# A change to a kernel

A Trainium2 kernel in Tile. Each change is traced through the code before it is run; then its result is given, and at the end why.

## The inputs

From the reference program:

~~~python
D_MODEL = 1024
BATCH = 1
SEQ = 256
DEPTH = 2
DEC_BATCH = 1
DEC_SEQ = 512
PAST_LEN = 128
N_HEADS = 8
N_KV_HEADS = 2
HEAD_DIM = 128
GROUP = N_HEADS // N_KV_HEADS
ATTN_W = N_HEADS * HEAD_DIM
KV_W = N_KV_HEADS * HEAD_DIM
Q_BLOCK = 128
ROPE_THETA = 10000.0
ROPE_AXIS_DIM = HEAD_DIM // 2
GRID_W = 64
D_CONV = 1024
CONV_K = 31
N_BRANCH = 2
D_FF = -(-8 * D_MODEL // (3 * 256)) * 256
EPS = 1e-6
D_IN = ATTN_W + 2 * KV_W + 2 * D_CONV + N_BRANCH * D_MODEL
kernel_name = "hybrid_conv_axial_gqa_encoder"
_drawn_inputs = setup_inputs
def setup_inputs(seed: int = 0) -> dict:
    key = jax.random.key(seed)
    ks = jax.random.split(key, 20)
    f32 = jnp.float32
    def nrm(k, shape, scale):
        return jax.random.normal(k, shape, f32) * scale
    def gain(k, shape):
        return 1.0 + 0.02 * jax.random.normal(k, shape, f32)
    return {
        "x_prompt": nrm(ks[0], (BATCH, SEQ, D_MODEL), 1.0),
        "x_sample": nrm(ks[1], (DEC_BATCH, DEC_SEQ, D_MODEL), 1.0),
        "g_mix": gain(ks[2], (DEPTH, D_MODEL)),
        "w_in": nrm(ks[3], (DEPTH, D_MODEL, D_IN), D_MODEL ** -0.5),
        "g_q": gain(ks[4], (DEPTH, HEAD_DIM)),
        "g_k": gain(ks[5], (DEPTH, HEAD_DIM)),
        "w_dw": nrm(ks[6], (DEPTH, CONV_K, D_CONV), CONV_K ** -0.5),
        "b_dw": nrm(ks[7], (DEPTH, D_CONV), 0.02),
        "ln_g": gain(ks[8], (DEPTH, D_CONV)),
        "ln_b": nrm(ks[9], (DEPTH, D_CONV), 0.02),
        "w_pw": nrm(ks[10], (DEPTH, D_CONV, D_MODEL), D_CONV ** -0.5),
        "b_gate": nrm(ks[11], (DEPTH, N_BRANCH * D_MODEL), 0.02),
        "w_out": nrm(ks[12], (DEPTH, D_MODEL, D_MODEL), D_MODEL ** -0.5),
        "g_ffn": gain(ks[13], (DEPTH, D_MODEL)),
        "w_gu": nrm(ks[14], (DEPTH, D_MODEL, 2 * D_FF), D_MODEL ** -0.5),
        "w_down": nrm(ks[15], (DEPTH, D_FF, D_MODEL), D_FF ** -0.5),
        "g_final": gain(ks[16], (D_MODEL,)),
    }
def setup_inputs(seed=0):
    import zlib
    import numpy as np
    out = dict(_drawn_inputs(seed))
    spreads = {}
    factors = {'g_mix': 4.723,
     'g_q': 8.0,
     'g_k': 8.0,
     'b_dw': 2.964,
     'ln_g': 4.964,
     'ln_b': 5.701,
     'b_gate': 8.0,
     'g_ffn': 2.757,
     'g_final': 2.861}
    for name, (base, spread) in spreads.items():
        noise = np.random.default_rng([zlib.crc32(name.encode()), seed]).standard_normal(out[name].shape)
        drawn = base * np.exp(spread * noise) if base else spread * noise
        out[name] = __import__('jax').numpy.asarray(drawn.astype(out[name].dtype))
    for name, factor in factors.items():
        out[name] = (out[name] * factor).astype(out[name].dtype)
    return out
~~~

## The kernel

This version passes the check below. Parts that the changes do not touch are left out, as marked.

~~~python
import heapq
from collections import deque
from contextlib import ExitStack
import numpy as np
import concourse.bacc as bacc
import concourse.bass as bass
import concourse.tile as tile
from concourse import mybir
from concourse.bass_utils import run_bass_kernel_spmd
from concourse.masks import make_identity
F32 = mybir.dt.float32
F32R = mybir.dt.float32r
# ... lines 13 to 16 left out
P = 128
D = 1024
KC = D // P
NP, NS = 256, 512
T = NP + NS
NT = T // P
L = 2
H, KV, HD = 8, 2, 128
GROUP = H // KV
CK = 31
PAD = CK // 2
DFF = 2816
NFF = DFF // P
EPS = 1e-6
GRID_W = 64
# ... lines 32 to 37 stand in the diff
V_GMIX, V_GFFN, V_GFIN, V_BDW, V_LNG, V_LNB, V_BGATE, V_WDW = 0, 8, 16, 24, 32, 40, 48, 64
VEC = V_WDW + CK * KC
W_QB, W_KB, W_VB = 0, H * HD, H * HD + KV * HD
W_U = W_VB + KV * HD
class Clock:
    def __init__(self):
        self.now = 0.0
        self.heap = []
        self.seq = 0
        self.dve = 0.0
        self.chains = [deque() for _ in range(3)]
        self.turn = 0
        self.waiting = deque()
        self.pump = lambda: None
    def at(self, dt, fn):
        heapq.heappush(self.heap, (self.now + dt, self.seq, fn))
        self.seq += 1
    def later(self, dt, fn):
        once = Once(fn)
        self.at(dt, once)
# ... lines 58 to 64 left out
    def tap(self):
        for c in self.chains[:2]:
            if not c and self.waiting:
                c.extend(self.waiting.popleft())
# ... lines 69 to 78 left out
    def force(self, y):
        while (y.normed is None or y.normed.fn is not None) and (self.heap or self.left()):
            if not self.tap():
                t, _, fn = heapq.heappop(self.heap)
                self.now = max(self.now, t)
                fn()
    def drain(self):
        while self.heap or self.left():
            while self.heap:
                t, _, fn = heapq.heappop(self.heap)
# ... lines 89 to 94 left out
class Vector:
    def __init__(self, engine, clock):
        self.engine, self.clock = engine, clock
# ... lines 98 to 106 left out
class Once:
    def __init__(self, fn):
        self.fn = fn
# ... lines 110 to 115 left out
class Ready:
    def need(self, p):
        pass
def trunk(tc, x_in, x_tok, w_a, w_qkv, w_pw, w_out, w_gu, w_down, vecs, gqk, rope, y_out):
    nc = tc.nc
    clock = Clock()
    vector = Vector(nc.vector, clock)
    with ExitStack() as ctx:
        cst = ctx.enter_context(tc.tile_pool(name="cst", bufs=1))
        wpool = ctx.enter_context(tc.tile_pool(name="wpool", bufs=1))
# ... lines 126 to 133 left out
            return upool.tile([P, CONV_N], dtype, name=name, tag="U", bufs=N_U)
        def U(name, dtype=F32):
            return UC(name, dtype)[:, :T]
        def Z(name, n=ZP):
            return wpool.tile([P, n], F32, name=name, tag="z", bufs=N_Z)
        def HT(name, dtype=F32, n=512):
            return upool.tile([P, n], dtype, name=name, tag="H", bufs=N_H)
        def XP(name, shape=(P, D), dtype=F32):
            return wpool.tile(list(shape), dtype, name=name, tag="xp", bufs=N_XP)
        def X(name, j):
            return XP(name)[:, :T] if j < N_XP else U(name)
        def PS(name):
            return psum.tile([P, 512], F32, name=name, tag="s", bufs=8)
        def S(name, n):
            return spool.tile([P, n], F32, name=name, tag="small", bufs=24)
        def vcol(l, base, j):
            return vec[:, l * VEC + base + j: l * VEC + base + j + 1]
        def mm(out, lhsT, rhs, start, stop, us=None):
            nc.tensor.matmul(out, lhsT, rhs, start=start, stop=stop)
            clock.now += us or out.shape[-1] / 2400.0
        def turn(out, in_):
            nc.tensor.transpose(out, in_, ident)
            clock.now += 0.109
        def act(out, in_, func=AF.Copy, **kw):
            nc.scalar.activation(out, in_, func, **kw)
        def sub_lo(engine, lo, x, hi):
            engine.tensor_tensor(lo, x, hi.bitcast(F32), op=ALU.subtract)
# ... lines 161 to 209 stand in the diff
                return w.out
# ... lines 211 to 217 stand in the diff
            def __getitem__(self, i):
                return weights.get(self.srcs[i])
            def free(self, *idx):
                for i in idx or range(len(self.srcs)):
                    weights.free(self.srcs[i])
        class Stream:
            def __init__(self):
# ... lines 225 to 233 stand in the diff
                        return False
                    self.ws = self.blocks[self.n][0]
                    self.gen = self.blocks[self.n][1](self.ws)
                    self.n += 1
                start = clock.now
                try:
                    next(self.gen)
                except StopIteration:
                    self.gen = None
                    self.ws.free()
                self.work += clock.now - start
                clock.tick()
                return True
            def run(self, end, stop=None):
                while self.work < end:
                    if stop is not None and self.done(stop):
                        return
                    if not self.step():
                        return
            def done(self, key):
                i = self.index[key]
                return self.n > i + 1 or (self.n == i + 1 and self.gen is None)
            def until(self, key):
                while not self.done(key):
                    self.step()
        weights = Weights()
        stream = Stream()
        clock.pump = weights.pump
        PASSES = ((0, 0), (0, 1), (1, 0))
        class Wide:
            def __init__(self, name):
                self.name, self.t = name, {}
            def cols(self, k, b, s):
                n = SPLITS[s][1]
                if s not in self.t:
                    self.t[s] = [wpool.tile([P, KC * n], F32R, name=f"{self.name}{v}{s}", tag=f"Q{s}", bufs=2)
                                 for v in "hl"]
                return self.t[s][b][:, k * n:(k + 1) * n]
            def cut(self, k, b, i):
                s, e = (0, i) if i < 2 else (1, i - 2)
# ... lines 274 to 283 stand in the diff
                for p, (a, b) in enumerate(PASSES):
                    mm(ps[:, :n], w[a][:, k * P:(k + 1) * P], hT.cols(k, b, s),
                       k == 0 and p == 0, k == KC - 1 and p == 2)
                if k % per == per - 1 and k < KC - 1:
                    yield
            yield
            return ps
        def proj_two(ws, hT, s, names):
            t0, n = SPLITS[s]
            ps = [PS(name) for name in names]
            for k in range(KC):
                for w, o in zip(ws, ps):
                    for p, (a, b) in enumerate(PASSES):
                        mm(o[:, :n], w[a][:, k * P:(k + 1) * P], hT.cols(k, b, s),
                           k == 0 and p == 0, k == KC - 1 and p == 2)
                if k % 2 and k < KC - 1:
                    yield
            yield
            return ps
        def proj_b(ws, hT, i, name):
            ps = PS(name)
            for k in range(KC):
                wk = slice((k % 4) * 256, (k % 4 + 1) * 256)
                for p, (a, b) in enumerate(PASSES):
                    mm(ps[:, :256], hT.cut(k, b, i), ws[k // 4][a][:, wk],
                       k == 0 and p == 0, k == KC - 1 and p == 2)
                if k == 3:
                    yield
# ... lines 312 to 320 stand in the diff
                t0, n = self.parts[p]
                sl = slice(t0, t0 + n)
                if j == 0:
                    act(self.ss[:, sl], self.x[j][:, sl], AF.Square)
                else:
                    sq = HT(f"{self.name}sq{j}_{p}")[:, :n]
                    if pool:
                        nc.gpsimd.tensor_tensor(sq, self.x[j][:, sl], self.x[j][:, sl], op=ALU.mult)
                    else:
                        act(sq, self.x[j][:, sl], AF.Square)
                    for f in self.jobs[p]:
                        f()
                    engine = nc.gpsimd if p and j in ADD_POOL else vector
                    self.jobs[p].append(Once(lambda: engine.tensor_tensor(
                        self.ss[:, sl], self.ss[:, sl], sq, op=ALU.add)))
                if j == KC - 1:
                    clock.at(N_ACC, self.jobs[p][-1])
                    self.finish(p)
            def finish(self, p):
                t0, n = self.parts[p]
                m = n // P
                vs, rb = S(f"{self.name}vs{p}", m), HT(f"{self.name}rb{p}")[:, :n]
                rstd = []
                def var():
                    ps = PS(f"{self.name}var{p}")
                    for i in range(m):
                        mm(ps[:, 2 * i:2 * i + 2], self.ss[:, t0 + i * P:t0 + (i + 1) * P], ones[:, 0:2], True, True, 0.1)
                    vector.tensor_copy(vs, ps[:, :2 * m].rearrange("p (i c) -> p i c", c=2)[:, :, 0])
                    rsqrt(vs, vs, 1.0, EPS)
                def spread():
                    vector.tensor_copy(rb.rearrange("p (i c) -> p i c", c=P),
                                       vs.rearrange("p (i c) -> p i c", c=1).broadcast_to([P, m, P]))
                def flip():
# ... lines 354 to 377 stand in the diff
                if getattr(y, which) is None:
                    setattr(y, which, Wide(name))
                h = getattr(y, which)
                act(h.cols(j, 0, p), t)
                return lambda: sub_lo(nc.gpsimd if j % 4 in LO_POOL[p] else vector, h.cols(j, 1, p), t, h.cols(j, 0, p))
            return out
        def layer_blocks(l):
# ... lines 385 to 391 stand in the diff
            y.nm = nm
            def tables():
                y.tabs = []
                gqk_sb = HT(nm("gqk"))
                rope_sb = XP(nm("rope"), (P, 2, 512))
                nc.sync.dma_start(gqk_sb, gqk)
                nc.sync.dma_start(rope_sb, rope.rearrange("a p c -> p a c"))
                clock.at(3.0, lambda: table_products(gqk_sb, rope_sb))
            def table_products(gqk_sb, rope_sb):
                for w in range(2):
# ... lines 402 to 406 left out
                    nc.gpsimd.tensor_tensor(tab[:, 0], cosb, gb, op=ALU.mult)
                    for a in range(2):
                        for f in range(2):
                            d0, s0 = a * 64 + f * 32, a * 64 + (1 - f) * 32
                            gs = g[:, s0:s0 + 32].rearrange("p (o c) -> p o c", o=1).broadcast_to([P, 4, 32])
                            nc.gpsimd.tensor_tensor(tab[:, 1, :, d0:d0 + 32], sinb[:, :, d0:d0 + 32], gs, op=ALU.mult)
                    y.tabs.append(tab)
            y.tables = tables
            def rope_body(w, name, done):
                def body(ws):
# ... lines 417 to 421 left out
                    def rotate(i, ps):
                        pos = i if i < 2 else i - 2
                        tt = HT(f"{name}t{i}")
                        raw, t2 = tt[:, 0:256], tt[:, 256:512]
# ... lines 426 to 450 left out
                    def flip(h):
                        def f():
                            for job in pre:
                                job()
                            hi, lo = outs[h] = (U(f"{name}Thi{h}", F32R), U(f"{name}Tlo{h}", F32R))
                            tps, sls = [], [slice(b * 384, (b + 1) * 384) for b in range(2)]
                            for b in range(2):
                                tps.append(PS(f"{name}T{h}_{b}")[:, :384])
                                for i in range(3):
                                    turn(tps[b][:, i * P:(i + 1) * P],
                                         holders[b][:, i * 256 + h * HD:i * 256 + (h + 1) * HD])
                            for b in range(2):
                                act(hi[:, sls[b]], tps[b])
                            for b in range(2):
                                sub_lo(vector, lo[:, sls[b]], tps[b], hi[:, sls[b]])
# ... lines 466 to 482 left out
            def set_q(g):
                def done(outs, rr, f):
                    y.q[g], y.srq[g] = (outs, f), rr
                return done
            def v_body(ws):
                y.v = [(U(nm(f"vhi{h}"), F32R), U(nm(f"vlo{h}"), F32R)) for h in range(KV)]
                for i in range(NT):
                    y.norm.need(0 if i < 2 else 1)
                    ps = yield from proj_b(ws, y.hT, i, nm(f"v{i}"))
                    sl = slice(i * P, (i + 1) * P)
# ... lines 493 to 496 left out
            def conv(j, z):
# ... lines 498 to 502 left out
                    def f():
                        vector.scalar_tensor_tensor(y.y[j], z[:, k:k + CONV_N], wcol(k), y.y[j],
                                                    op0=ALU.mult, op1=ALU.add)
# ... lines 506 to 510 left out
                def add():
                    if y.ysum is None:
                        y.ysum = XP(nm("ysum"))[:, :CONV_N]
                        nc.gpsimd.tensor_copy(y.ysum, y.y[j])
                    else:
                        nc.gpsimd.tensor_tensor(y.ysum, y.ysum, y.y[j], op=ALU.add)
                    y.convs += 1
                    if y.convs == KC:
                        clock.at(LN_AFTER, lambda: channel_norm(y))
                taps = [tap(k) for k in range(1, CK - 1)] + [last]
                clock.waiting.append([first] + taps)
            def ag_half(j, ws, w0, s, part):
# ... lines 523 to 533 left out
                if l in TWO_AG and (j, s) == (0, 0):
                    pg, pa = yield from proj_two([ws[w0], ws[w0 + 1]], y.hT, s, [nm(f"ug{j}_{s}"), nm(f"ua{j}_{s}")])
                    act(sg[:, t0:t0 + n], pg[:, :n])
                else:
                    pg = yield from proj_a(ws[w0], y.hT, s, nm(f"ug{j}_{s}"))
# ... lines 539 to 553 left out
            def ag_body(*js):
                def body(ws):
                    parts = [{} for _ in js]
# ... lines 557 to 562 left out
            def gl_body(idx):
                def body(ws):
# ... lines 565 to 567 left out
                    for s, (t0, n) in enumerate(SPLITS):
                        pg = yield from proj_a(ws[0], y.hT, s, nm(f"gl{idx}_{s}"))
# ... lines 570 to 580 left out
            for b in FILL:
                kind, _, n = b.partition(":")
# ... lines 583 to 590 left out
                else:
                    g = {"k": 0, "v": 1, "q": 2 + n}[kind]
                    body = {"k": lambda: rope_body(1, nm("k"), set_k), "v": lambda: v_body,
                            "q": lambda: rope_body(0, nm(f"q{n}"), set_q(n))}[kind]()
                    stream.add([key], nm(f"wqkv{g}"), [w_qkv[l, g, k] for k in range(2)], body)
            def pw_gate(j, mj, gj, pcs, t0, n):
                sl = slice(t0, t0 + n)
                def gate():
# ... lines 599 to 604 left out
                    hi, lo = y.mT[-1]
# ... lines 606 to 608 left out
            def pw_body(*js):
                def body(ws):
# ... lines 611 to 615 left out
                    pcs, parts = {}, {}
                    for s in range(2):
                        if s == 0 and len(js) > 1:
                            two = yield from proj_two([ws[e] for e in range(2)], y.zT, s, [nm(f"c{j}_{s}") for j in js])
                            pcs.update({(j, s): ps for j, ps in zip(js, two)})
                            continue
                        for e, j in enumerate(js):
# ... lines 623 to 625 left out
                            if s == (0 if apart else 1):
                                parts[j] = U(nm(f"mj{j}")), U(nm(f"gj{j}"))
                                nc.sync.dma_start(parts[j][1], g_dram[l][j])
                                nc.sync.dma_start(parts[j][0], m_dram[l][j])
                            pcs[j, s] = yield from proj_a(ws[e], y.zT, s, nm(f"c{j}_{s}"))
                            if s == 1:
                                ws.free(e)
                            if apart:
                                pw_gate(j, *parts[j], [(s, pcs.pop((j, s)))], *SPLITS[s])
                            elif s == 1:
                                pw_gate(j, *parts[j], [(r, pcs.pop((j, r))) for r in range(2)], 0, T)
# ... lines 637 to 642 stand in the diff
                        for f in y.gates:
                            f()
# ... lines 645 to 655 stand in the diff
                            if s == 1:
                                ws.free(e)
# ... lines 658 to 694 stand in the diff
                def body(ws):
                    parts = LAST if last and l == L - 1 else SPLITS
                    norm = None
                    if last and l < L - 1:
                        nxt = layers[l + 1]
                        norm = nxt.norm = Norm(nxt.nm("n1"), y.xs, lambda j: vcol(l + 1, V_GMIX, j), parts,
                                               split_into(nxt, "hT", nxt.nm("h1")))
                    elif last:
                        norm = Norm("nf", y.xs, lambda j: vcol(l, V_GFIN, j), parts, give, place=True)
                    end = len(parts) - 1
                    chunks = range(2 * len(cs))
                    order = [(chunks, j, p) for j in range(KC) for p in range(len(parts))]
                    if last:
                        order = [(es, j, p) for p in range(len(parts))
                                 for es in ((chunks,) if p and l == L - 1 else (chunks[:2], chunks[2:])) for j in range(KC)]
                    for es, j, p in order:
                        t0, n = parts[p]
                        ps = PS(nm(f"d{cs[0] + es[0]}_{j}_{p}"))
                        for e in es:
                            for q, (a, b) in enumerate(PASSES):
                                mm(ps[:, :n], ws[e][a][:, j * P:(j + 1) * P], y.acts[cs[0] + e][b][:, t0:t0 + n],
                                   e == es[0] and q == 0, e == es[-1] and q == 2)
                        yield
                        xs = y.xs[j][:, t0:t0 + n]
                        vector.tensor_tensor(xs, ps[:, :n], xs, op=ALU.add)
                        if p == end and j == KC - 1:
                            ws.free(*es)
                        if not last or es[-1] != chunks[-1]:
                            continue
                        norm.add(j, p)
                        if l < L - 1 and p == end:
                            nc.sync.dma_start(x_dram[j], y.xs[j])
                    for c in cs:
                        y.acts.pop(c), y.acts.pop(c + 1)
                return body
            def give(j, p, t):
                t0, n = LAST[p]
# ... lines 732 to 739 stand in the diff
            add_gu(0, 1)
            for c in range(2, NFF, 2):
                add_gu(c)
                if c < NFF - 2:
                    add_down(c - 2)
                add_gu(c + 1)
            add_down(NFF - 4, NFF - 2)
            return y
        def sigmoids(y):
            for i, (_, f) in enumerate(y.sig):
                f(SIG_FIRST + SIG_EACH * i)
            y.sig.clear()
        def flush(y):
            if len(y.sig) >= SIG_MAX or (any(ag for ag, _ in y.sig) and clock.left() < SIG_LEFT):
                sigmoids(y)
        def attention(y):
            l, nm = y.l, y.nm
            probs, pairs, jobs, outs = {}, {}, {}, []
# ... lines 758 to 788 left out
            def flip(n):
# ... lines 790 to 793 left out
                hi, lo = pairs[n // 2]
# ... lines 795 to 806 left out
            def values(m):
# ... lines 808 to 811 left out
                hi, lo = pairs.pop(m)
# ... lines 813 to 826 left out
                def out():
                    vector.tensor_tensor(mh, av[:, :256], y.sga[h][:, ts], op=ALU.mult)
                    nc.sync.dma_start(m_dram[l][h][:, ts], mh)
                    if t == 4:
                        y.m_done += 1
# ... lines 832 to 863 left out
        YO = (0, ZOFF[1] - PAD)
# ... lines 865 to 881 left out
                def add():
                    if j:
                        a, b = sqs[0][:, :CONV_N], sqs.pop()[:, :CONV_N]
                        vector.tensor_tensor(a, a, b, op=ALU.add)
                    if j == KC - 1:
                        clock.at(VAR_AFTER, variance)
                def f():
                    for s, (t0, n) in enumerate(SPLITS):
                        sl = slice(YO[s], YO[s] + n)
                        vector.tensor_tensor(ys[j][:, sl], ys[j][:, sl], mean[s][:, :n], op=ALU.subtract)
                    clock.at(0.5, square)
# ... lines 893 to 914 left out
            def scale(j):
                def f():
                    for s, (t0, n) in enumerate(SPLITS):
                        sl = slice(YO[s], YO[s] + n)
                        vector.tensor_tensor(ys[j][:, sl], ys[j][:, sl], rstd[s][:, :n], op=ALU.mult)
                    if j in SILU_AT:
                        clock.at(0.5, lambda: silus(j))
                return f
# ... lines 923 to 931 left out
        def split_z(y):
            def part(j, s):
                n = SPLITS[s][1]
                src = y.y[j][:, YO[s]:YO[s] + n]
                hi, lo = y.zT.cols(j, 0, s), y.zT.cols(j, 1, s)
                act(hi, src)
                sub_lo(nc.gpsimd if j % 2 else vector, lo, src, hi)
# ... lines 939 to 969 left out
        y.norm, y.hT = Ready(), Wide("L0_h1")
# ... lines 971 to 977 left out
        def turned(ps, s, j, tiles):
            t0, n = SPLITS[s]
# ... lines 980 to 991 left out
        weights.next = 1e9
# ... lines 993 to 995 left out
        banks = {j: PS(f"xT0_{j}") for j in range(0, KC, 2)}
# ... lines 997 to 999 left out
        for j, ps in banks.items():
# ... lines 1001 to 1013 left out
        stream.step()
        stream.step()
        for j in range(KC):
            ps = PS(f"xT1_{j}")
            turned(ps, 1, j, range(4))
            taken(ps, 1, j)
            if j == 3:
                stream.step()
        weights.next = 0.0
        for y in layers:
            clock.at(TABLES_AT if y.l else 1.0, y.tables)
            for b in FILL[:BEFORE]:
                stream.until((y.l, b))
                flush(y)
            attention(y)
            stream.until((y.l, f"down:{NFF - 2}"))
        clock.drain()
FILL = ["ag2", "k", "q:0", "gl:0", "ag:4", "ag:2", "ag:3", "gl:8", "v", "gl:9", "gl:1", "q:1", "ag:5", "ag:6",
        "gl:10", "gl:2", "q:2", "ag:7", "gl:3", "gl:14", "gl:12", "gl:4", "gl:11", "q:3", "gl:5", "gl:13", "gl:7",
# ... lines 1033 to 1039 stand in the diff
FILL_US = 6.3
LATE_US = 3.7
PW_MAX = 10
PW_START = 3.0
ZS_AT = 2.3
ZS_STEP = 0.6
# ... lines 1046 to 1051 left out
W_STEP = 2.9
# ... lines 1053 to 1063 left out
ADD_POOL = (1, 3, 5)
N_ACC = 0.8
N_STEPS = ((1.2, 1.0), (2.8, 0.8), (3.4, 1.0), (3.5, 1.2))
N_EACH = (0.5, 0.8)
N_Z = 3
N_H = 6
N_U = 24
N_WS = 4
N_WH = 8
N_XP = 6
def _rope_tables():
    half = HD // 4
# ... lines 1076 to 1114 left out
        "w_gu": _tile_a(i["w_gu"]),
# ... lines 1116 to 1131 left out
~~~

## The check

Each version is built for the chip and then run in the instruction-level simulator with its race detector on. The run must end, and the outputs must be finite and agree with the reference within bounds. A version can fail by a data race, a semaphore race, a deadlock, NaN or inf, wrong values, a read of memory that it has not written, or a refusal by the build. The simulator fills memory that was never written with NaN and refuses most reads of bytes that still belong to an earlier tile. Tile gives a tile its slot at its first write; tiles of one tag take their slots in the order in which the code first writes them, while other ready work may be reordered; a deadlock over slots is found when the kernel is built.

## Change 1, to the kernel above

~~~diff
--- before.py
+++ after.py
@@ -32,6 +32,9 @@
 THETA = 10000.0
 SPLITS = ((0, NP), (NP, NS))
 LAST = ((0, 512), (512, 256))
+HN = T // 2
+HALVES = ((0, HN), (HN, HN))
+KH = KC // 2
 ZP = PAD + NP + PAD + NS + PAD
 ZOFF = (PAD, PAD + NP + PAD)
 CONV_N = ZP - 2 * PAD
@@ -161,49 +164,103 @@
         def rsqrt(out, in_, scale, eps):
             nc.gpsimd.tensor_scalar(in_, in_, scale, eps, op0=ALU.mult, op1=ALU.add)
             nc.gpsimd.tensor_tensor(out, in_, nhalf[:, :in_.shape[-1]], op=ALU.pow)
-        class Source:
+        class Stage:
             def __init__(self, name, src):
-                self.name, self.src, self.stage, self.out, self.live = name, src, None, None, False
+                self.name, self.src, self.tile = name, src, None
             def load(self):
-                self.stage = wpool.tile([P, 1024], F32, name="st_" + self.name, tag="ws", bufs=N_WS)
-                nc.sync.dma_start(self.stage, self.src)
-            def split(self, engines):
+                self.tile = wpool.tile([P, 1024], F32, name="st_" + self.name, tag="ws", bufs=N_WS)
+                nc.sync.dma_start(self.tile, self.src)
+        class Unit:
+            size, step, last = 2, 2, 1
+            def __init__(self, name, stages):
+                self.name, self.stages, self.out, self.live = name, stages, None, False
+            def make(self, engines):
                 hi = wpool.tile([P, 1024], F32R, name="hi_" + self.name, tag="wh", bufs=N_WH)
                 lo = wpool.tile([P, 1024], F32R, name="lo_" + self.name, tag="wh", bufs=N_WH)
-                act(hi, self.stage)
+                stage = self.stages[0].tile
+                act(hi, stage)
                 n = 1024 // len(engines)
                 for i, e in enumerate(engines):
                     sl = slice(i * n, (i + 1) * n)
-                    sub_lo(e, lo[:, sl], self.stage[:, sl], hi[:, sl])
+                    sub_lo(e, lo[:, sl], stage[:, sl], hi[:, sl])
                 self.out = (hi, lo)
+        class Quarter(Unit):
+            size, step = 1, 1
+            def __init__(self, name, quad, m, last):
+                super().__init__(f"{name}m{m}", quad.stages)
+                self.quad, self.m, self.last = quad, m, last
+            def make(self, engines):
+                src = self.quad.operand(self.m)
+                both = wpool.tile([P, 1024], F32R, name="wq_" + self.name, tag="wh", bufs=N_WH)
+                hi, lo = both[:, :512], both[:, 512:]
+                act(hi, src)
+                sub_lo(engines[0], lo, src, hi)
+                self.out = (hi, lo)
+        class Quad:
+            def __init__(self, name, stages, cut):
+                self.name, self.stages, self.cut, self.sums = name, stages, cut, {}
+            def total(self, i):
+                if i not in self.sums:
+                    b = lambda r, c: self.cut(self.stages, r, c)
+                    x, z = {1: lambda: (b(1, 2), b(1, 1)), 2: lambda: (b(2, 2), self.total(1)),
+                            3: lambda: (b(2, 2), b(1, 2)), 4: lambda: (b(2, 1), self.total(2))}[i]()
+                    t = HT(f"T{i}_{self.name}")
+                    vector.tensor_tensor(t, x, z, op=ALU.subtract)
+                    self.sums[i] = t
+                return self.sums[i]
+            def operand(self, m):
+                return {1: lambda: self.cut(self.stages, 1, 1), 2: lambda: self.cut(self.stages, 2, 1),
+                        3: lambda: self.cut(self.stages, 2, 2), 4: lambda: self.total(4), 5: lambda: self.total(1),
+                        6: lambda: self.total(2), 7: lambda: self.total(3)}[m]()
         class Weights:
             def __init__(self):
-                self.all, self.loaded, self.ready, self.live, self.next = [], 0, 0, 0, 0.0
+                self.all, self.stages = [], []
+                self.loaded, self.staged, self.ready, self.live, self.next = 0, 0, 0, 0, 0.0
             def add(self, name, srcs):
-                new = [Source(f"{name}_{i}", src) for i, src in enumerate(srcs)]
+                new = []
+                for i, src in enumerate(srcs):
+                    stage = Stage(f"{name}_{i}", src)
+                    self.stages.append(stage)
+                    new.append(Unit(f"{name}_{i}", [stage]))
+                self.all.extend(new)
+                return new
+            def add_quads(self, name, pairs, cut, order):
+                quads = []
+                for i, srcs in enumerate(pairs):
+                    stages = [Stage(f"{name}_{2 * i + j}", src) for j, src in enumerate(srcs)]
+                    self.stages.extend(stages)
+                    quads.append(Quad(f"{name}_{i}", stages, cut))
+                new = [Quarter(f"{name}_{e}", quads[e], m, 2 * (e not in [q for _, q in order[n + 1:]]))
+                       for n, (m, e) in enumerate(order)]
                 self.all.extend(new)
                 return new
             def load(self):
-                if self.loaded < len(self.all) and self.loaded - self.ready < N_WS:
-                    self.all[self.loaded].load()
+                if self.loaded < len(self.stages) and self.staged < N_WS:
+                    self.stages[self.loaded].load()
                     self.loaded += 1
+                    self.staged += 1
                     return True
                 return False
+            def here(self, w):
+                return all(stage.tile is not None for stage in w.stages)
             def split(self, engines=(nc.gpsimd,)):
-                while self.loaded <= self.ready:
-                    self.load()
                 w = self.all[self.ready]
-                assert self.live < N_WH // 2
-                self.live += 1
+                while not self.here(w):
+                    assert self.load()
+                assert self.live + w.size <= N_WH
+                self.live += w.size
                 w.live = True
-                w.split(engines)
+                w.make(engines)
+                self.staged -= w.last
                 self.ready += 1
-                self.next = max(self.next, clock.now + W_STEP)
+                self.next = max(self.next, clock.now + W_STEP * w.step / 2)
             def pump(self):
                 while self.load():
                     pass
-                if self.ready < self.loaded and clock.now >= self.next and self.live < N_WH // 2:
-                    self.split()
+                if self.ready < len(self.all) and clock.now >= self.next:
+                    w = self.all[self.ready]
+                    if self.here(w) and self.live + w.size <= N_WH:
+                        self.split()
             def get(self, w):
                 while w.out is None:
                     self.split()
@@ -211,7 +268,7 @@
             def free(self, w):
                 if w.live:
                     w.live = False
-                    self.live -= 1
+                    self.live -= w.size
         class Handle:
             def __init__(self, srcs):
                 self.srcs = srcs
@@ -225,9 +282,11 @@
                 self.blocks, self.index = [], {}
                 self.n, self.gen, self.ws, self.work = 0, None, None, 0.0
             def add(self, keys, name, srcs, body):
+                self.put(keys, weights.add(name, srcs), body)
+            def put(self, keys, units, body):
                 for key in keys:
                     self.index[key] = len(self.blocks)
-                self.blocks.append((Handle(weights.add(name, srcs)), body))
+                self.blocks.append((Handle(units), body))
             def step(self):
                 if self.gen is None:
                     if self.n >= len(self.blocks):
@@ -274,10 +333,46 @@
                 return self.cols(k, b, s)[:, e * P:(e + 1) * P]
         class Chunks(list):
             def cols(self, k, b, s):
-                t0, n = SPLITS[s]
+                t0, n = HALVES[s]
                 return self[k][b][:, t0:t0 + n]
-        def proj_a(w, hT, s, name):
-            t0, n = SPLITS[s]
+        class Seven:
+            ROOM = (("Q1", KC * 512), ("Q1", KC * 512), ("Q0", KC * 256), ("Q0", KC * 256))
+            def __init__(self, name):
+                self.name, self.piece, self.free, self.n = name, {}, [], 0
+            def cols(self, m, k, b):
+                if (m, k, b) not in self.piece:
+                    if not self.free:
+                        if self.n < len(self.ROOM):
+                            tag, n = self.ROOM[self.n]
+                            t = wpool.tile([P, n], F32R, name=f"{self.name}_{self.n}", tag=tag, bufs=2)
+                        else:
+                            t, n = U(f"{self.name}_{self.n}", F32R), T
+                        self.n += 1
+                        self.free = [t[:, i * HN:(i + 1) * HN] for i in range(n // HN)]
+                    self.piece[m, k, b] = self.free.pop(0)
+                return self.piece[m, k, b]
+        def seven(ws, order, h, ready, name, done):
+            banks = {}
+            for n, (m, e) in enumerate(order):
+                ready(m)
+                w = ws[n]
+                at = {2: 1, 3: 5}.get(m, m)
+                if at == m:
+                    banks[e, m] = PS(f"{name}{e}m{m}")
+                ps = banks[e, at][:, :HN]
+                for k in range(KH):
+                    for p, (a, b) in enumerate(PASSES):
+                        nc.tensor.matmul(ps, w[a][:, k * P:(k + 1) * P], h.cols(m, k, b),
+                                         start=at == m and k == 0 and p == 0, stop=k == KH - 1 and p == 2,
+                                         skip_group_check=at != m)
+                        clock.now += HN / 2400.0
+                    if k == 1:
+                        yield
+                ws.free(n)
+                done(m, e, banks)
+                yield
+        def proj_a(w, hT, s, name, parts=SPLITS):
+            t0, n = parts[s]
             ps = PS(name)
             per = 4 if s == 0 else 2
             for k in range(KC):
@@ -312,9 +407,12 @@
             yield
             return ps
         class Norm:
-            def __init__(self, name, x, gain, parts, out, place=False):
+            def __init__(self, name, x, gain, parts, out, place=False, to=None, order=None, more=None):
                 self.name, self.x, self.gain, self.parts, self.out = name, x, gain, parts, out
-                self.place = place
+                self.place, self.to = place, to
+                self.order = order or [range(KC)] * len(parts)
+                self.more = more or [[] for _ in parts]
+                self.marks = {}
                 self.ss = U(name + "ss")
                 self.jobs = [[] for _ in parts]
             def add(self, j, p, pool=False):
@@ -354,24 +452,30 @@
                     rstd.append(PS(f"{self.name}R{p}"))
                     for i in range(m):
                         turn(rstd[0][:, i * P:(i + 1) * P], rb[:, i * P:(i + 1) * P])
-                def scale(j):
+                def scale(i):
                     def f():
-                        if j < KC:
-                            t = self.x[j][:, t0:t0 + n] if self.place else HT(f"{self.name}t{j}_{p}")[:, :n]
+                        if i < KC:
+                            j = self.order[p][i]
+                            t = (self.to(j, p) if self.to else self.x[j][:, t0:t0 + n] if self.place
+                                 else HT(f"{self.name}t{j}_{p}")[:, :n])
                             vector.scalar_tensor_tensor(t, self.x[j][:, t0:t0 + n], self.gain(j), rstd[0][:, :n],
                                                         op0=ALU.mult, op1=ALU.mult)
                             last.append(self.out(j, p, t))
-                        if j:
-                            last[j - 1]()
+                        if i:
+                            last[i - 1]()
                     return f
                 last = []
                 e = n / 512.0
                 steps = list(zip(N_STEPS, (var, spread, flip)))
                 steps += [((N_STEPS[3][0] + N_EACH[0] * j, N_STEPS[3][1] + N_EACH[1] * j), scale(j)) for j in range(KC + 1)]
+                for i, f in enumerate(self.more[p]):
+                    j = KC + 1 + i
+                    steps.append(((N_STEPS[3][0] + N_EACH[0] * j, N_STEPS[3][1] + N_EACH[1] * j), f))
                 for dt, f in steps:
                     self.jobs[p].append(clock.later(dt[0] + dt[1] * e, f))
-            def need(self, p):
-                for f in self.jobs[p]:
+            def need(self, p, more=None):
+                jobs = self.jobs[p]
+                for f in jobs if more is None else jobs[:len(jobs) - len(self.more[p]) + more]:
                     f()
         def split_into(y, which, name):
             def out(j, p, t):
@@ -385,7 +489,7 @@
             y = Layer()
             y.l, y.hT, y.norm, y.gated = l, None, None, set()
             y.q, y.srq, y.sga, y.y, y.ysum, y.sig, y.convs = {}, {}, {}, {}, None, [], 0
-            y.mT, y.xs, y.h2, y.norm2, y.acts, y.silu = Chunks(), [], None, None, {}, {}
+            y.mT, y.xs, y.h2, y.norm2, y.acts, y.silu, y.up = Chunks(), [], None, None, {}, {}, {}
             y.z_live, y.h_free, y.m_done, y.silus, y.split = 0, 0, 0, 0, 0
             y.gates, y.zs, y.zT, y.normed = [], [], Wide(f"L{l}_zs"), None
             nm = lambda s: f"L{l}_{s}"
@@ -637,6 +741,42 @@
                 return body
             for js in ((0, 1),) + tuple((j,) for j in range(2, KC)):
                 stream.add([(l, f"pw:{j}") for j in js], nm(f"wpw{js[0]}"), [w_pw[l, j] for j in js], pw_body(*js))
+            def ffn_norm():
+                y.h2 = Seven(nm("h2"))
+                raw, tot = {}, {}
+                def to(j, p):
+                    k, half = j % KH, j // KH
+                    if (k, p) not in raw:
+                        raw[k, p] = U(nm(f"hr{k}_{p}"))
+                    return raw[k, p][:, half * HN:(half + 1) * HN]
+                def cut(m, k, t, engine):
+                    hi, lo = y.h2.cols(m, k, 0), y.h2.cols(m, k, 1)
+                    act(hi, t)
+                    return lambda: sub_lo(engine, lo, t, hi)
+                def out(j, p, t):
+                    k = j % KH
+                    if p == 0:
+                        return cut(1 if j < KH else 2, k, t, nc.gpsimd if j % 2 else vector)
+                    if j >= KH:
+                        return cut(4, k, t, nc.gpsimd)
+                    if k % 2 == 0:
+                        tot[k] = tot[k + 1] = U(nm(f"hs{k}"))
+                    s = part(k)
+                    vector.tensor_tensor(s, t, to(k + KH, 1), op=ALU.add)
+                    return cut(5, k, s, vector if k == 3 else nc.gpsimd)
+                def part(k):
+                    return tot[k][:, (k % 2) * HN:(k % 2 + 1) * HN]
+                def more(m, k):
+                    def f():
+                        a11, a12, a21, s = to(k, 0), to(k + KH, 0), to(k, 1), part(k)
+                        d, x, z = {6: (s, s, a11), 7: (a21, a11, a21), 3: (a12, a12, s)}[m]
+                        vector.tensor_tensor(d, x, z, op=ALU.subtract)
+                        low = cut(m, k, d, vector if k % 2 else nc.gpsimd)
+                        clock.at(0.3, low) if not k % 2 else low()
+                    return f
+                return Norm(nm("n2"), y.xs, lambda j: vcol(l, V_GFFN, j), HALVES, out, to=to,
+                            order=[range(KC), [*range(KH, KC), *range(KH)]],
+                            more=[[], [more(m, k) for m in (6, 7, 3) for k in range(KH)]])
             def out_body(*js):
                 def body(ws):
                     if js[0] == 0:
@@ -645,11 +785,10 @@
                         for j in range(KC):
                             y.xs.append(X(nm(f"x{j}"), j))
                             nc.sync.dma_start(y.xs[j], x_in[j] if l == 0 else x_dram[j])
-                        y.norm2 = Norm(nm("n2"), y.xs, lambda j: vcol(l, V_GFFN, j), SPLITS,
-                                       split_into(y, "h2", nm("h2")))
-                    for s, (t0, n) in enumerate(SPLITS):
+                        y.norm2 = ffn_norm()
+                    for s, (t0, n) in enumerate(HALVES):
                         for e, j in enumerate(js):
-                            ps = yield from proj_a(ws[e], y.mT, s, nm(f"o{j}_{s}"))
+                            ps = yield from proj_a(ws[e], y.mT, s, nm(f"o{j}_{s}"), HALVES)
                             xs = y.xs[j][:, t0:t0 + n]
                             vector.tensor_tensor(xs, ps[:, :n], xs, op=ALU.add)
                             y.norm2.add(j, s)
@@ -658,37 +797,59 @@
                 return body
             for js in tuple((j,) for j in range(KC - 2)) + ((KC - 2, KC - 1),):
                 stream.add([(l, f"out:{j}") for j in js], nm(f"wo{js[0]}"), [w_out[l, j] for j in js], out_body(*js))
-            def gu_half(c, ws, w0, s):
-                if s == 0:
-                    y.silu[c] = U(nm(f"silu{c}"))
-                t = y.silu[c]
-                t0, n = SPLITS[s]
-                sl = slice(t0, t0 + n)
-                y.norm2.need(s)
-                if c == 0 and s in TWO_GU:
-                    pg, pu = yield from proj_two([ws[w0], ws[w0 + 1]], y.h2, s, [nm(f"fg{c}_{s}"), nm(f"fu{c}_{s}")])
-                    act(t[:, sl], pg[:, :n], AF.Silu)
-                    if s == 1:
-                        ws.free(w0)
-                else:
-                    pg = yield from proj_a(ws[w0], y.h2, s, nm(f"fg{c}_{s}"))
-                    act(t[:, sl], pg[:, :n], AF.Silu)
-                    if s == 1:
-                        ws.free(w0)
-                    pu = yield from proj_a(ws[w0 + 1], y.h2, s, nm(f"fu{c}_{s}"))
-                vector.tensor_tensor(t[:, sl], pu[:, :n], t[:, sl], op=ALU.mult)
-                if s == 1:
-                    ws.free(w0 + 1)
+            def gu_cut(stages, r, c):
+                return stages[c - 1].tile[:, (r - 1) * 512:r * 512]
+            def gu_body(order, *cs):
+                tmp = {}
+                def ready(m):
+                    if m in (1, 2):
+                        y.norm2.need(0)
+                    else:
+                        y.norm2.need(1, {4: 0, 5: 0, 6: KH, 7: 2 * KH, 3: 3 * KH}[m])
+                def done(m, e, banks):
+                    c = cs[e]
+                    bank = lambda i: banks[e, i][:, :HN]
+                    first, second = slice(0, HN), slice(HN, T)
+                    if m == 1:
+                        z = Z(nm(f"fz{c}"))
+                        tmp[e] = z[:, :HN], z[:, HN:T]
+                        act(tmp[e][0], bank(1))
+                    elif m == 2:
+                        if c not in y.silu:
+                            y.silu[c] = U(nm(f"silu{c}"))
+                        act(y.silu[c][:, first], bank(1), AF.Silu)
+                    elif m == 6:
+                        m1, u2 = tmp[e]
+                        vector.tensor_tensor(u2, bank(6), m1, op=ALU.add)
+                    elif m == 7:
+                        if c not in y.silu:
+                            y.silu[c] = U(nm(f"silu{c}"))
+                        g = y.silu[c]
+                        up = y.up[c] = (U if e else Z)(nm(f"fu{c}"))[:, :T]
+                        u3, u2 = tmp[e]
+                        vector.tensor_tensor(u3, bank(7), u2, op=ALU.add)
+                        vector.tensor_tensor(up[:, second], bank(5), u3, op=ALU.add)
+                        vector.tensor_tensor(g[:, second], bank(4), u3, op=ALU.add)
+                        def half():
+                            act(g[:, second], g[:, second], AF.Silu)
+                            clock.at(0.6, lambda: vector.tensor_tensor(
+                                g[:, second], g[:, second], up[:, second], op=ALU.mult))
+                        clock.at(1.6, half)
+                    elif m == 3:
+                        finish(c, e, bank)
+                def finish(c, e, bank):
+                    first = slice(0, HN)
+                    g, up = y.silu.pop(c), y.up.pop(c)
                     hi, lo = U(nm(f"acthi{c}"), F32R), U(nm(f"actlo{c}"), F32R)
-                    act(hi, t)
-                    sub_lo(vector, lo, t, hi)
+                    vector.tensor_tensor(up[:, first], bank(5), tmp[e][1], op=ALU.add)
+                    vector.tensor_tensor(g[:, first], g[:, first], up[:, first], op=ALU.mult)
                     y.acts[c] = (hi, lo)
-                    y.silu.pop(c)
-            def gu_body(*cs):
+                    def parts():
+                        act(hi, g)
+                        clock.at(1.0, lambda: sub_lo(vector, lo, g, hi))
+                    clock.at(1.5, parts)
                 def body(ws):
-                    for s in range(2):
-                        for e, c in enumerate(cs):
-                            yield from gu_half(c, ws, 2 * e, s)
+                    yield from seven(ws, order, y.h2, ready, nm(f"f{cs[0]}"), done)
                 return body
             def down_body(*cs):
                 last = cs[-1] == NFF - 2
@@ -732,8 +893,12 @@
                 nc.sync.dma_start(y_out[j, :, t0:t0 + n], t)
                 return lambda: None
             def add_gu(*cs):
-                stream.add([(l, f"gu:{c}") for c in cs], nm(f"wgu{cs[0]}"),
-                           [w_gu[l, b + c] for c in cs for b in (0, NFF)], gu_body(*cs))
+                order = [(m, e) for m in (1, 4, 5, 6, 7, 2, 3) for e in range(1)]
+                if len(cs) > 1:
+                    order = [(m, e) for m in (1, 2, 4, 5, 6, 7, 3) for e in range(len(cs))]
+                units = weights.add_quads(nm(f"wgu{cs[0]}"), [[w_gu[l, b + c] for b in (0, NFF)] for c in cs],
+                                          gu_cut, order)
+                stream.put([(l, f"gu:{c}") for c in cs], units, gu_body(order, *cs))
             def add_down(*cs):
                 stream.add([(l, f"down:{c}") for c in cs], nm(f"wd{cs[0]}"), [w_down[l, c + e] for c in cs for e in range(2)],
                            down_body(*cs))
@@ -1033,7 +1198,6 @@
         "gl:15", "gl:6"]
 SILU_AT = (5, 7)
 TWO_AG = (1,)
-TWO_GU = (1,)
 BEFORE = 7
 SIG_MAX = 3
 SIG_LEFT = 25
~~~

### Trace

1. The diff, hunk by hunk.
- Constants: `HN` = 384, `HALVES`, `KH` = 4.
- `Source` becomes `Stage`, `Unit`, `Quarter` and `Quad`. Tags are `ws` (4 slots), `wh` (8) and `H` for the weight sums.
- `Weights` counts stages apart from units. `free` subtracts `w.size`, and `Stream.put` is new.
- `Chunks.cols` uses `HALVES`. `Seven` carves pieces of 384 columns out of `Q1`, `Q0` and `U` tiles, and `seven` runs the products into PSUM tag `s`.
- `proj_a` takes `parts`. `Norm` takes `to`, `order` and `more`, and `need` can stop early.
- `ffn_norm` replaces the split into `h2`, and `out_body` runs on `HALVES`.
- `gu_body`, `finish` and `add_gu` replace `gu_half`. `TWO_GU` goes.

2. Is the algebra right? Let A be activations (token half, k half) and B be weights, with `gu_cut(stages, r, c)` giving k half r of gate (c=1) or up (c=2). `total` gives T1 = B12−B11, T2 = B22−T1, T3 = B22−B12 and total 4 = B21−T2. The activations are S1 = A21+A22 (m5), S2 = S1−A11 (m6), S3 = A11−A21 (m7) and S4 = A12−S2 (m3). Gate first is M1+M2 and up first is M1+M6+M5+M3. Gate second is M1+M6+M7+M4, with the sign folded into total 4, and up second is M1+M6+M7+M5. `done` and `finish` form exactly these.

3. PSUM: `at = {2: 1, 3: 5}` makes M2 add onto bank 1 and M3 onto bank 5. `start` is true only for `at == m and k == 0 and p == 0`. Each bank holds a single tile of 384 fp32 (1536 of 2048 bytes), so no other group clears its bits, which is the rule the Trainium skill's PSUM page gives. `done(1)` reads bank 1 before M2 adds; that page allows a synchronised read of a partial sum, and Tile orders it. Closed.

4. Does the early M1 copy survive? `tmp[e][0]` holds M1 and `tmp[e][1]` holds U2. At m = 7, `u3, u2 = tmp[e]` overwrites the M1 half after m = 6 has read it. `finish` adds `tmp[e][1]` = U2 to bank 5 (M5+M3), which is right.

5. Slots of `wh`: a `Quarter` has size 1 and takes one tile of 1024, with hi and lo as its halves; a `Unit` has size 2 and takes two. `live + size <= 8` matches `N_WH`. Stages: `last` is 2 on the last quarter of a quad and 0 before. A pair needs 4 stages, equal to `N_WS`. Closed.

6. Slots of `U` in the first pair: `Seven` makes 56 pieces. `ROOM` gives 10+10+5+5 = 30, and the other 26 take 13 `U` tiles. Before m3 the live tiles are 2 of x, 8 `hr`, 2 `hs`, 9 of `Seven` and 2 `silu`, or 23. The four `hr{k}_1` end with m7's cuts, and four more `Seven` tiles follow. That gives 23, then 24 with `fu1`, equal to `N_U`. No cycle appears.

7. Are all lo pieces written before the products read them? `more` ends with `clock.at(0.3, low) if not k % 2 else low()`. For even k the job writes only hi and queues the lo write for 0.3 later. `need` runs the job, not the queued `low`. The question is whether `low` is emitted before the matmul with b = 1 in `PASSES`.

8. Times, with 0 at `finish(1)`, reached when the last out block ends. n = 384, so e = 0.75. Scale 0 is at 3.5+0.9 = 4.4, and each step adds 0.5+0.6 = 1.1. Job i of `more` is at 4.4+1.1·(9+i):
- m6: i = 0..3, at 14.3 to 17.6.
- m7: i = 4..7, first at 18.7.
- m3: i = 8..11, first at 23.1.

9. The stream: one product is 12 matmuls of 384/2400 = 0.16, so 1.92, with a `yield` after k = 1 and one after `done`. Ticks therefore come every 0.96. The p = 1 `var` adds 3·0.1 and `flip` adds 3·0.109, together 0.627. The p = 0 versions ran earlier, since `finish(0)` was 7.68 of matmuls before. `order` for a pair is (1, 2, 4, 5, 6, 7, 3), two products each.

10. m6 starts at 8·1.92+0.627 = 15.987. Its k = 0 job (14.3) runs at tick 15.027, `low` falls due at 15.327, and tick 15.987 emits it before the product. k = 2 is forced by `need`; its `low` falls due 0.3 later and is emitted at the tick after k = 1, before k = 2 is read. Closed.

11. m7 starts at 10·1.92+0.627 = 19.827. Its k = 0 job (18.7) runs at tick 18.867, and `low`, due at 19.167, is emitted at tick 19.827. Closed, but the margin has shrunk: jobs advance 4.4 per operand and products 3.84.

12. m3 starts at 12·1.92+0.627 = 23.667. Its k = 0 job is due at 23.1, while the ticks are 22.707 and 23.667. It runs at 23.667 at the earliest, or is forced by `ready(3)` at that same time. `at` pushes `self.now + dt`, so `low` is due at 23.967. No further tick comes before `seven` issues k = 0, p = 1, which reads `h.cols(3, 0, 1)`. The body of `tick` is left out; the reading assumes that it runs only events that are due.

13. What lies in those bytes? m3's pieces are numbers 48 to 55, and number 48 opens a fresh `U` tile: k = 0 hi is `[:384]`, lo is `[384:768]`. Only `act(hi, t)` has written it, so the tile has its slot, but the lo half still holds an earlier `U` tile's data, or nothing. Tile orders accesses by the code's order, so a write traced after the read cannot feed it. k = 2's `low` is emitted at the tick after k = 1, in time.

14. Other places: `Norm.order` puts j ≥ 4 first for p = 1, so `to(k + KH, 1)` is written before `part(k)` adds it. `proj_a` on `mT` has 384 columns, inside a bank. `silu` and `up` deferred jobs run at 1.6+0.6, while `parts` waits 1.5 after `finish`, two products after m7, so `g` is complete. Nothing else breaks.

15. Forecast: the algebra, banks and slots hold. The first fault met would be in layer 0's first gate-up pair, where M3's k = 0 matmul takes a lo operand whose write is still queued. It follows from the clock on every schedule, unless the unprinted `tick` emits events early. The simulator should refuse the read as unwritten or stale bytes, before any NaN could travel.

Verdict before the run: it reads memory that it has not written, or goes out of bounds (chance of passing: 27 in 100).

### Result

The version read memory that it had not written, or went out of bounds.

~~~text
RuntimeError: Attempt to read data for sbuf tensor L0_h2_13_6759 (id: 664) accessed memory that's potentially conflicting with
  - L0_hr0_1_6505 (line 137, 
~~~

## Trying a fix

Steps 12 and 13 found it: `L0_h2_13` is the `U` tile of pieces 48 and 49, whose unwritten lo half still belongs to `L0_hr0_1`. The message is cut after that name. The lo write must be traced inside the job that `need` forces.

~~~diff
--- before.py
+++ after.py
@@ -773,5 +773,5 @@
                         vector.tensor_tensor(d, x, z, op=ALU.subtract)
                         low = cut(m, k, d, vector if k % 2 else nc.gpsimd)
-                        clock.at(0.3, low) if not k % 2 else low()
+                        low()
                     return f
                 return Norm(nm("n2"), y.xs, lambda j: vcol(l, V_GFFN, j), HALVES, out, to=to,
~~~

Every job of `more` now traces hi and lo together, so `need` cannot return with a lo half unwritten, for m6, m7 or m3 in either layer. No tile is added and first writes keep their order, so slot totals stand. The lo writes for even k merely enter the Pool queue earlier. What remains is a second fault behind the first, in the deferred `half` and `parts`, whose times leave room before `down` reads. Chance of passing: 80 in 100.

The patched version passed the check.

The pass confirms that the deferred lo write was the fault and that no second one hid behind it within the check; the patched version was not run on a chip. The patch cures the fault: hi and lo are traced in one job that `need` forces. It gives up the 0.3 delay on the lo writes for even k, for m6 and m7 too, where steps 10 and 11 found those that they followed (k = 0 and 2 of m6, k = 0 of m7) in time. No run tested the m3 case alone.

## Why change 1 failed

Tile takes the dependences between accesses from the order in which the code issues them, so a write traced later cannot feed an earlier read. Before the change `h2` came from `split_into`, whose lo write `scale` called one step later through `last[j - 1]()`. The last such call was itself a job, and `need` ran every job. A chip would be harmed too: the matmul would multiply old activation bytes as the lo part.

The trace in hindsight. Step 12 decided it, with step 13 naming the bytes. The message confirms both. Recounted: 56 pieces, 30 in `ROOM`, 13 `U` tiles; 14.3, 18.7 and 23.1 for the jobs; 15.987, 19.827 and 23.667 for the products. Step 12 rested on the left-out `tick` running only due events, as it said; the result supports that. Step 13's "or nothing" is settled as an earlier tile's data. The patched version supports the algebra, bank and slot steps within the check.

To carry over. When a change defers part of an operand's write on a builder-side clock, check that the call guarding the consumer also forces that part. Where it does not, compare the job spacing (4.4 per operand here) with the consumer's (3.84) for the last operand as well as the first.
